# Reordered ScalarE and VectorE work at the end of the plain FFN tiles, with a split slot-release wait at the first product pair

A Trainium2 kernel in raw Bass, reviewed for correctness before it was run.

## The reference

~~~python
import jax, jax.numpy as jnp
from jax import lax
import numpy as np
D_MODEL = 1024
BATCH = 1
SEQ = 512
DEPTH = 1
D_FF = 2816
POOL_WIDTH = D_MODEL // 2
POOL_WINDOWS = (2, 4, 8, 16)
N_POOL_GROUPS = len(POOL_WINDOWS)
POOL_GROUP = POOL_WIDTH // N_POOL_GROUPS
HEAD_DIM = 64
N_HEADS = D_MODEL // HEAD_DIM
N_KV_HEADS = N_HEADS // 8
GQA_GROUP = N_HEADS // N_KV_HEADS
WINDOW = 128
BLOCK = 128
ATTN_WIDTH = N_HEADS * HEAD_DIM
KV_WIDTH = N_KV_HEADS * HEAD_DIM
N_BRANCHES = 2
IN_WIDTH = POOL_WIDTH + ATTN_WIDTH + 2 * KV_WIDTH + N_BRANCHES * D_MODEL
RMS_EPS = 1e-6
kernel_name = "hybrid_pool_swa_sink_macaron_layer"
def rmsnorm(x, g):
    xf = x.astype(jnp.float32)
    y = xf * lax.rsqrt(jnp.mean(xf * xf, axis=-1, keepdims=True) + RMS_EPS)
    return (y * g.astype(jnp.float32)).astype(x.dtype)
def swiglu(x, w_gate, w_up, w_down):
    return (jax.nn.silu(x @ w_gate) * (x @ w_up)) @ w_down
def causal_pool_mixer(xp, pool_w, pool_scale):
    B, S, P = xp.shape
    xf = xp.astype(jnp.float32)
    csum = jnp.concatenate([jnp.zeros((B, 1, P), jnp.float32), jnp.cumsum(xf, axis=1)], axis=1)
    t = jnp.arange(S)
    pooled = []
    for gi, w in enumerate(POOL_WINDOWS):
        cg = csum[..., gi * POOL_GROUP:(gi + 1) * POOL_GROUP]
        start = jnp.maximum(t + 1 - w, 0)
        window_sum = cg[:, 1:, :] - cg[:, start, :]
        count = jnp.minimum(t + 1, w).astype(jnp.float32)
        pooled.append(window_sum / count[None, :, None])
    pooled = (jnp.concatenate(pooled, axis=-1) - xf).astype(xp.dtype)
    pooled = pooled.reshape(B, S, N_POOL_GROUPS, POOL_GROUP)
    mixed = jnp.einsum('bsgc,gcd->bsgd', pooled, pool_w).reshape(B, S, P)
    return mixed * pool_scale
def sliding_window_sink_attention(q, k, v, q_norm, k_norm, sinks):
    B, S = q.shape[0], q.shape[1]
    nb = S // BLOCK
    q = rmsnorm(q, q_norm)
    k = rmsnorm(k, k_norm)
    qb = q.reshape(B, nb, BLOCK, N_KV_HEADS, GQA_GROUP, HEAD_DIM)
    kb = k.reshape(B, nb, BLOCK, N_KV_HEADS, HEAD_DIM)
    vb = v.reshape(B, nb, BLOCK, N_KV_HEADS, HEAD_DIM)
    pad = ((0, 0), (1, 0), (0, 0), (0, 0), (0, 0))
    kk = jnp.concatenate([jnp.pad(kb, pad)[:, :-1], kb], axis=2)
    vv = jnp.concatenate([jnp.pad(vb, pad)[:, :-1], vb], axis=2)
    scores = jnp.einsum('bnqhgd,bnkhd->bnhgqk', qb, kk).astype(jnp.float32) * (HEAD_DIM ** -0.5)
    qi = jnp.arange(BLOCK)[:, None]
    kj = jnp.arange(2 * BLOCK)[None, :] - BLOCK
    rel = qi - kj
    band = (rel >= 0) & (rel < WINDOW)
    in_seq = (jnp.arange(nb)[:, None, None] > 0) | (kj[None] >= 0)
    mask = band[None] & in_seq
    scores = jnp.where(mask[None, :, None, None], scores, jnp.finfo(jnp.float32).min)
    sink = jnp.broadcast_to(sinks.astype(jnp.float32).reshape(1, 1, N_KV_HEADS, GQA_GROUP, 1, 1),
                            scores.shape[:-1] + (1,))
    probs = jax.nn.softmax(jnp.concatenate([scores, sink], axis=-1), axis=-1)[..., :-1]
    out = jnp.einsum('bnhgqk,bnkhd->bnqhgd', probs.astype(vv.dtype), vv)
    return out.reshape(B, S, ATTN_WIDTH)
def setup_inputs(seed: int = 0) -> dict:
    key = jax.random.key(seed)
    ks = jax.random.split(key, 24)
    f32 = jnp.float32
    def nrm(k, shape, fan_in):
        return jax.random.normal(k, shape, f32) * (fan_in ** -0.5)
    def gain(k, shape):
        return jnp.ones(shape, f32) + 0.02 * jax.random.normal(k, shape, f32)
    return {
        "x": jax.random.normal(ks[0], (BATCH, SEQ, D_MODEL), f32),
        "ffn1_norm": gain(ks[1], (D_MODEL,)),
        "ffn1_w_gate": nrm(ks[2], (D_MODEL, D_FF), D_MODEL),
        "ffn1_w_up": nrm(ks[3], (D_MODEL, D_FF), D_MODEL),
        "ffn1_w_down": nrm(ks[4], (D_FF, D_MODEL), D_FF),
        "mix_norm": gain(ks[5], (D_MODEL,)),
        "w_in": nrm(ks[6], (D_MODEL, IN_WIDTH), D_MODEL),
        "pool_w": nrm(ks[7], (N_POOL_GROUPS, POOL_GROUP, POOL_GROUP), POOL_GROUP),
        "pool_scale": gain(ks[8], (POOL_WIDTH,)),
        "w_pool_out": nrm(ks[9], (POOL_WIDTH, D_MODEL), POOL_WIDTH),
        "q_norm": gain(ks[10], (HEAD_DIM,)),
        "k_norm": gain(ks[11], (HEAD_DIM,)),
        "sinks": 0.5 * jax.random.normal(ks[12], (N_HEADS,), f32),
        "w_attn_out": nrm(ks[13], (ATTN_WIDTH, D_MODEL), ATTN_WIDTH),
        "gate_bias": 0.01 * jax.random.normal(ks[14], (N_BRANCHES * D_MODEL,), f32),
        "w_out": nrm(ks[15], (D_MODEL, D_MODEL), D_MODEL),
        "ffn2_norm": gain(ks[16], (D_MODEL,)),
        "ffn2_w_gate": nrm(ks[17], (D_MODEL, D_FF), D_MODEL),
        "ffn2_w_up": nrm(ks[18], (D_MODEL, D_FF), D_MODEL),
        "ffn2_w_down": nrm(ks[19], (D_FF, D_MODEL), D_FF),
    }
def reference(x, ffn1_norm, ffn1_w_gate, ffn1_w_up, ffn1_w_down, mix_norm, w_in, pool_w,
              pool_scale, w_pool_out, q_norm, k_norm, sinks, w_attn_out, gate_bias, w_out,
              ffn2_norm, ffn2_w_gate, ffn2_w_up, ffn2_w_down):
    B, S, _ = x.shape
    h = x
    for _layer in range(DEPTH):
        h = h + 0.5 * swiglu(rmsnorm(h, ffn1_norm), ffn1_w_gate, ffn1_w_up, ffn1_w_down)
        u = rmsnorm(h, mix_norm)
        proj = u @ w_in
        o = 0
        xp = proj[..., o:o + POOL_WIDTH]; o += POOL_WIDTH
        q = proj[..., o:o + ATTN_WIDTH].reshape(B, S, N_HEADS, HEAD_DIM); o += ATTN_WIDTH
        k = proj[..., o:o + KV_WIDTH].reshape(B, S, N_KV_HEADS, HEAD_DIM); o += KV_WIDTH
        v = proj[..., o:o + KV_WIDTH].reshape(B, S, N_KV_HEADS, HEAD_DIM); o += KV_WIDTH
        gates = jax.nn.sigmoid(proj[..., o:o + N_BRANCHES * D_MODEL] + gate_bias)
        gate_pool = gates[..., :D_MODEL]
        gate_attn = gates[..., D_MODEL:]
        branch_pool = causal_pool_mixer(xp, pool_w, pool_scale) @ w_pool_out
        branch_attn = sliding_window_sink_attention(q, k, v, q_norm, k_norm, sinks) @ w_attn_out
        merged = gate_pool * branch_pool + gate_attn * branch_attn
        h = h + merged @ w_out
        h = h + 0.5 * swiglu(rmsnorm(h, ffn2_norm), ffn2_w_gate, ffn2_w_up, ffn2_w_down)
    return h
_drawn_inputs = setup_inputs
def setup_inputs(seed=0):
    import zlib
    import numpy as np
    out = dict(_drawn_inputs(seed))
    spreads = {}
    factors = {'ffn1_norm': 6.111,
     'mix_norm': 5.659,
     'pool_scale': 20.523,
     'q_norm': 45.022,
     'k_norm': 45.226,
     'sinks': 200.0,
     'gate_bias': 33.041,
     'ffn2_norm': 24.849}
    for name, (base, spread) in spreads.items():
        noise = np.random.default_rng([zlib.crc32(name.encode()), seed]).standard_normal(out[name].shape)
        drawn = base * np.exp(spread * noise) if base else spread * noise
        out[name] = __import__('jax').numpy.asarray(drawn.astype(out[name].dtype))
    for name, factor in factors.items():
        out[name] = (out[name] * factor).astype(out[name].dtype)
    return out
~~~

## The kernel before

This version passed the check below.

Parts that the change does not touch are left out, as marked.

~~~python
from contextlib import ExitStack
import numpy as np
import concourse.bass as bass
from concourse import mybir
F32 = mybir.dt.float32
F32R = mybir.dt.float32r
ALU = mybir.AluOpType
ACT = mybir.ActivationFunctionType
P = 128
TOK = 512
D = 1024
DT = D // P
FF = 2816
FT = FF // P
POOL_WINDOWS = (2, 4, 8, 16)
PG = len(POOL_WINDOWS)
PAD = max(POOL_WINDOWS)
HD = 64
KV = 2
QT = 8
BLK = 128
NB = TOK // BLK
EPS = 1e-6
MASKED = -1e30
SLOTS = 4
TILES = 8
UNIT = TILES * P
HALF = DT // 2
DOWN = FT * HALF // TILES
HT = TOK // 2
PLAIN = (6, 6)
PAIRS = tuple((FT - p) // 2 for p in PLAIN)
STEPS = 14
U_GU1 = 0
U_DN1 = U_GU1 + 2 * PLAIN[0]
U_POOL = U_DN1 + 2 * DOWN
U_K = U_POOL + PG
U_V = U_K + 1
U_Q = U_V + 1
U_PO = U_Q + QT
U_GATE = U_PO + PG
U_AO = U_GATE + 2 * DT
U_WO = U_AO + DT
U_GU2 = U_WO + DT
U_DN2 = U_GU2 + 2 * PLAIN[1]
UNITS = U_DN2 + 2 * DOWN
D_PAIRS = (2 * PLAIN[0], U_DN2 + 4 * PAIRS[0])
AHEAD = ((U_DN1, 0), (U_DN2, 4 * PAIRS[0]), (UNITS, 4 * (PAIRS[0] + PAIRS[1])))
X_PIECES = (0, 1, 2, 4, 6, DT)
QUARTERS = ((0, 0), (2, 0), (0, 1), (2, 1))
C_ONES, C_ID, C_HEADS, C_MASK, C_INV = 0, 128, 256, 384, 640
CONSTS = C_INV + PG * PAD
P_N1, P_MIX, P_N2, P_PSC, P_QN, P_KN, P_BIAS, P_SINK = 0, 8, 16, 24, 28, 29, 30, 46
PARAMS = 62
M_H = 16512
M_CONSTS = M_H + DT * TOK * 4
M_PARAMS = M_CONSTS + CONSTS * 4
M_BIAS = M_PARAMS + 256
M_RINV = M_BIAS + 64
M_GATE_W = M_RINV + TOK * 4
M_UP_S4 = M_GATE_W + 17 * 2048
M_RAW = M_UP_S4 + 4096
M_HIGH = M_RAW + SLOTS * UNIT * 4
M_STAGE = M_HIGH + SLOTS * UNIT * 4
M_MOVING = M_STAGE + 12288
M_HID = M_MOVING + 15 * 4096
M_HID_H = M_MOVING + 3 * 4096
M_LOW = M_STAGE + 6144
M_MIX = M_LOW + SLOTS * UNIT * 4
SUM_BANK = (3, 0, 3)
def plain_bank(f):
    return 2 * ((f + 2) % 4)
B21, B22, B11, B12 = range(4)
NT2, NT1, T3, T4 = range(4)
def layer_kernel(nc, x_in, consts_in, params_in, poolw_in, weights_in, out):
    ctx = ExitStack()
    with ctx:
        def put(name, shape, at, dt=F32):
            return nc.alloc_sbuf_tensor_at(name, shape, dt, offset=at)
        def sem(name):
            return ctx.enter_context(nc.semaphore(name))
# ... lines 82 to 97 left out
        head_cols = consts[:, C_HEADS:C_HEADS + P:HD]
        hid = put("hidden", [P, FT, TOK], M_HID)
        hid_l = put("hidden_low", [P, FT, TOK], M_HID, F32R)
        hid_h = put("hidden_high", [P, FT, TOK], M_HID_H, F32R)
# ... lines 102 to 181 left out
        psum = ctx.enter_context(nc.psum_tensor("psum", [P, 8, TOK], F32))
# ... lines 183 to 205 left out
        ffn1, ffn2 = [{name: sem(f"ffn{n}_{name}") for name in (
            "gate_scaled", "gate_tanh", "gate_silu", "up_scaled", "hidden", "hidden_high", "hidden_low",
            "down_tile")} for n in (1, 2)]
        u_scaled = sem("u_blocks_scaled")
# ... lines 210 to 400 left out
        def _(pe):
# ... lines 402 to 454 left out
            def plain(n, base, F):
# ... lines 456 to 462 left out
                else:
                    first_units(xh, xl)
                for f in range(2, PLAIN[n]):
                    k = f % 2
                    if f >= 4:
# ... lines 468 to 483 left out
            def pair(n, i, F):
# ... lines 485 to 491 left out
                def a11(k, w):
# ... lines 493 to 495 left out
                    else:
                        pe.wait_ge(F["up_scaled" if k else "gate_scaled"], PLAIN[n] - 3)
                    moving(1)
                    multiply(x + k, w["a_h"][:, one], w["a_l"][:, one], ub_h[:, B11], ub_l[:, B11], True)
                def a12(k, w):
                    if i:
                        pe.wait_ge(part_summed, 6 * g - 5 + k)
                    else:
                        pe.wait_ge(F["up_scaled" if k else "gate_scaled"], PLAIN[n] - 2)
                    moving(2)
                    multiply(2 + k, w["a_h"][:, two], w["a_l"][:, two], ub_h[:, B21], ub_l[:, B21], True)
                def s2(k, w):
                    pe.wait_ge(w["low"], 3 * g + 2)
                    pe.wait_ge(part_copied, 6 * g + 1 + k)
                    moving(3)
                    multiply(x + k, w["s2_h"], w["s2_l"], ts_h[:, NT2], ts_l[:, NT2], False)
                def s1(k, w):
                    pe.wait_ge(w["low"], 3 * g + 3)
                    if i:
                        pe.wait_ge(part_summed, 6 * g - 2 + 2 * k)
                    else:
                        pe.wait_ge(F["up_scaled" if k else "gate_scaled"], PLAIN[n])
                    moving(4)
                    multiply(6 + k, w["s31_h"][:, two], w["s31_l"][s][:, two], ts_h[:, NT1], ts_l[:, NT1], True)
                def s3(k, w):
                    pe.wait_ge(part_copied, 6 * g + 3 + 2 * k)
# ... lines 522 to 564 left out
            def ffn(n, base, F):
                plain(n, base, F)
                for i in range(PAIRS[n]):
                    pair(n, i, F)
                ffn_down(n, base + 2 * PLAIN[n], F)
            ffn(0, U_GU1, ffn1)
            def proj_bank(u):
# ... lines 572 to 688 left out
                for j in range(1, SLOTS):
                    step(nb, j)
                step(nb + 1, 0)
            for j in range(1, SLOTS):
                step(NB - 1, j)
            early, late = range(0, TILES // 2), range(TILES // 2, TILES)
            pe.wait_ge(masked, 16 * NB + 1)
            pe.wait_ge(attn_low, 8 * NB - 3)
            project(U_AO, 0, 4, oh, ol, tiles=early)
            turn(NB - 1, SLOTS - 1)
            project(U_AO + 1, 1, 5, oh, ol, tiles=early)
            weigh(NB - 1, SLOTS - 1)
            project(U_AO, 0, 4, oh, ol, tiles=range(TILES // 2, TILES - 2))
            pe.wait_ge(attn_low, 8 * NB + 1)
            project(U_AO, 0, 4, oh, ol, tiles=range(TILES - 2, TILES))
            project(U_AO + 1, 1, 5, oh, ol, tiles=late)
            project(U_AO + 2, 2, 6, oh, ol)
            project(U_AO + 3, 3, 7, oh, ol)
            for j in range(SLOTS):
                pe.wait_ge(attn_gated, j + 1)
                project(U_AO + SLOTS + j, j, 4 + j, oh, ol)
            for j in range(SLOTS):
                project(U_WO + j, j, j, mg_h, mg_l, merged_low if j == 0 else None)
            for j in range(SLOTS):
                pe.wait_ge(h_ready[2], j + 1)
                project(U_WO + SLOTS + j, j, j, mg_h, mg_l)
            ffn(1, U_GU2, ffn2)
        @block.scalar
        def _(act):
            def refill(u, s, i=0, first=False):
                if not first:
                    act.wait_ge(unit_used, u - SLOTS + 1)
                act.wait_ge(raw_landed[s], 16 * i)
                act.activation(high[:, s, :], raw[:, s, :], ACT.Copy).then_inc(high_done, 1)
            def next_unit(u0, i=0):
                refill(u0 + SLOTS + SLOTS * i, u0 % SLOTS, u0 // SLOTS + 2 + i)
            def scale_high(n, c):
                if n:
                    act.wait_ge(h_ready[n], c + 1)
                else:
                    act.wait_ge(x_landed[sum(c >= first for first in X_PIECES[1:])], 16)
                act.activation(u_of[n][0][:, bass.ds(c, 1), :], h[:, bass.ds(c, 1), :], ACT.Identity,
                               scale=at(gains[n], c)).then_inc(u_high[n], 1)
            def square(n, c, k):
                back = 5 if n == 0 else 2
                act.wait_ge(summed[n], c - back + 2 if k >= back else 1)
                act.activation(square_of(n, k), h[:, bass.ds(c, 1), :].rearrange("p a t -> p (a t)"),
                               ACT.Square).then_inc(squared[n], 1)
            def root(n):
                act.wait_ge(var_ready, n + 1)
                act.activation(sq[:, 1, :], sq[:, 0, :], ACT.Sqrt).then_inc(root_ready, 1)
            def gate_tanh_tile(f, F):
                k = f % 2
                act.wait_ge(F["gate_scaled"], f + 1)
                act.activation(th[:, k, :], gate_t[:, k, :], ACT.Tanh, scale=0.5).then_inc(F["gate_tanh"], 1)
            def block_high(n, b):
                act.wait_ge(u_scaled, DT * (n + 1))
                act.activation(ub_h[:, b], ub[:, b], ACT.Copy).then_inc(moving_high, 1)
            def sum_high(n, t, count):
                act.wait_ge(ts_summed, 4 * n + count)
                act.activation(ts_h[:, t], ts[:, t], ACT.Copy).then_inc(moving_high, 1)
            def high_a1(g, w):
                act.wait_ge(w["a_landed"], 16 * (g + 1))
                act.activation(w["a_h"][:, :], w["a"][:, :], ACT.Copy).then_inc(w["high"], 1)
            def high_s2(g, w):
                act.wait_ge(w["summed"], 2 * g + 1)
                act.activation(w["s2_h"][:, :], w["s2"][:, :], ACT.Copy).then_inc(w["high"], 1)
            def high_s31(g, w):
                act.wait_ge(w["s31_summed"][g % 2], 16 * (g // 2 + 1))
                act.activation(w["s31_h"][:, :], w["s31"][g % 2][:, :], ACT.Copy).then_inc(w["high"], 1)
            def high_late(g, w):
                act.wait_ge(w["summed"], 2 * g + 2)
                act.activation(w["s4_h"][:, :], w["s4"][g % 2][:, :], ACT.Copy).then_inc(w["high"], 1)
                act.wait_ge(w["a22_landed"], 16 * (g + 1))
                act.activation(w["a22_h"][:, :], w["a22"][:, :], ACT.Copy).then_inc(w["high"], 1)
            def copy_part(to, bank):
                act.activation(to, psum[:, bank, 0:HT], ACT.Copy).then_inc(part_copied, 1)
            def hidden_high(n, f, F):
                if f < PLAIN[n]:
                    act.wait_ge(F["hidden"], f + 1)
                else:
                    i, second = (f - PLAIN[n]) // 2, (f - PLAIN[n]) % 2
                    act.wait_ge(pair_hidden, 3 * (first_pair(n) + i) + (3 if second else 1))
                act.activation(hid_h[:, f, :], hid[:, f, :], ACT.Copy).then_inc(F["hidden_high"], 1)
            def plain(n, base, F):
                g = first_pair(n)
                if n:
                    next_unit(base)
                    next_unit(base + 1)
                else:
                    next_unit(base + 1)
                    next_unit(base + 2)
                    next_unit(base + 3)
                gate_tanh_tile(0, F)
                next_unit(base + (2 if n else 4))
                for b in (B11, B21, B22):
                    block_high(n, b)
                if n:
                    next_unit(base + 3)
                gate_tanh_tile(1, F)
                next_unit(base + (4 if n else 5))
                for t, count in ((NT2, 2), (NT1, 2), (T3, 3), (T4, 4)):
                    sum_high(n, t, count)
                next_unit(base + (5 if n else 6))
                gate_tanh_tile(2, F)
                next_unit(base + (6 if n else 7))
                high_a1(g, gate_w)
                if n:
                    next_unit(base + 7)
                gate_tanh_tile(3, F)
                high_s2(g, gate_w)
                high_s31(g, gate_w)
                gate_tanh_tile(4, F)
                high_a1(g, up_w)
                gate_tanh_tile(5, F)
                high_s2(g, up_w)
                high_s31(g, up_w)
            def pair(n, i, base, F):
                g = first_pair(n) + i
                x = 4 * ((i + PAIRS[n]) % 2)
                more = i + 1 < PAIRS[n]
                left, right = slice(0, HT), slice(HT, TOK)
                act.wait_ge(product, done(n, i, 0))
                if i:
                    act.wait_ge(pair_hidden, 3 * g - 2)
                else:
                    act.wait_ge(F["hidden"], PLAIN[n])
                copy_part(gate_t[:, 0, left], x)
                if i:
                    act.wait_ge(product, done(n, i - 1, 12))
                high_late(g, gate_w)
                act.wait_ge(product, done(n, i, 2))
                copy_part(up[:, 0, left], x + 1)
                if i:
                    act.wait_ge(product, done(n, i - 1, 13))
                else:
                    act.wait_ge(unit_used, base + 2 * PLAIN[n])
                high_late(g, up_w)
                act.wait_ge(product, done(n, i, 4))
                copy_part(gate_t[:, 0, right], x)
                act.wait_ge(product, done(n, i, 5))
                if i:
                    act.wait_ge(pair_hidden, 3 * g)
                copy_part(gate_t[:, 1, right], 6)
                if more:
                    high_a1(g + 1, gate_w)
                act.wait_ge(product, done(n, i, 6))
                copy_part(up[:, 0, right], x + 1)
                act.wait_ge(product, done(n, i, 7))
                copy_part(up[:, 1, right], 7)
                if more:
                    high_a1(g + 1, up_w)
                    high_s2(g + 1, gate_w)
                    act.wait_ge(product, done(n, i, 8))
                    high_s31(g + 1, gate_w)
                else:
                    refill(base + 2 * PLAIN[n], 0, U_DN1 // SLOTS + 1 if not n else U_DN2 // SLOTS + 1, first=True)
                    for f in range(4):
                        hidden_high(n, f, F)
                act.wait_ge(part_summed, 6 * g + 4)
                if i:
                    act.wait_ge(pair_silu, 3 * g)
                act.activation(th[:, 0, :], gate_t[:, 0, :], ACT.Tanh, scale=0.5).then_inc(pair_tanh, 1)
                if more:
                    high_s2(g + 1, up_w)
                    act.wait_ge(product, done(n, i, 10))
                    high_s31(g + 1, up_w)
                else:
                    hidden_high(n, 4, F)
                    hidden_high(n, 5, F)
                act.activation(th[:, 1, right], gate_t[:, 1, right], ACT.Tanh, scale=-0.5).then_inc(pair_tanh, 1)
                act.wait_ge(product, done(n, i, 12))
                act.activation(th[:, 1, left], psum[:, x, left], ACT.Tanh, scale=-0.5).then_inc(pair_tanh, 1)
            def ffn_up(n, base, F):
                plain(n, base, F)
                for i in range(PAIRS[n]):
                    pair(n, i, base, F)
            def hidden_down(n, base, F):
                b = base + 2 * PLAIN[n]
                act.wait_ge(product, done(n, PAIRS[n] - 1, 10))
                refill(b + 1, 1, (b + 1) // SLOTS + 1, first=True)
                hidden_high(n, 6, F)
                hidden_high(n, 7, F)
                act.wait_ge(product, done(n, PAIRS[n] - 1, 13))
                refill(b + 2, 2, (b + 2) // SLOTS + 1, first=True)
                hidden_high(n, 8, F)
                hidden_high(n, 9, F)
                refill(b + 3, 3, (b + 3) // SLOTS + 1, first=True)
                for c2 in range(DOWN):
                    for f in range(2 * c2 + 10, min(2 * c2 + 12, FT)):
                        hidden_high(n, f, F)
                    if c2 < DOWN - 1:
                        next_unit(b + c2)
            def down_half(b, n, half):
                if half:
                    for u in range(b, b + DOWN - 1):
                        if u + SLOTS < UNITS:
                            next_unit(u)
                if n:
                    for j in range(HALF):
                        scale_high(n, HALF * half + j)
                if b + 10 + SLOTS < UNITS:
                    next_unit(b + 10)
                if n:
                    for j in range(HALF):
                        c = HALF * half + j
                        square(n, c, c)
            act.wait_ge(params_landed, 16)
            act.activation(half_bias[:, :], params[:, P_BIAS:P_BIAS + 2 * DT], ACT.Copy, scale=0.5).then_inc(init_done, 1)
            def quarter(i):
                u, cols = QUARTERS[i][0], slice(QUARTERS[i][1] * 2 * P, (QUARTERS[i][1] + 1) * 2 * P)
                act.wait_ge(quarter_landed[i], 16)
                act.activation(high[:, u:u + 2, cols], raw[:, u:u + 2, cols], ACT.Copy).then_inc(quarter_high, 1)
            def second_half(u):
                act.wait_ge(raw_landed[u], 16)
                act.activation(high[:, u, UNIT // 2:UNIT], raw[:, u, UNIT // 2:UNIT], ACT.Copy).then_inc(high_done, 1)
            scale_high(0, 0)
            quarter(0)
            scale_high(0, 1)
            quarter(1)
            scale_high(0, 2)
            scale_high(0, 3)
            quarter(2)
            quarter(3)
            scale_high(0, 4)
            scale_high(0, 5)
            second_half(0)
            scale_high(0, 6)
            scale_high(0, 7)
            for u in range(1, SLOTS):
                second_half(u)
            for c in range(DT):
                square(0, c, c)
            next_unit(U_GU1)
            root(0)
            ffn_up(0, U_GU1, ffn1)
            hidden_down(0, U_GU1, ffn1)
            down_half(U_DN1, 1, 0)
            down_half(U_DN1 + DOWN, 1, 1)
            def stage_qk(nb):
                if not (isinstance(nb, int) and nb == 0):
                    act.wait_ge(scored, 4 * nb)
                act.activation(qs_h[:, :, :], q[:, :, bass.ds(nb * BLK, BLK)], ACT.Identity,
                               scale=params[:, P_QN:P_QN + 1]).then_inc(q_block_high, 1)
                act.activation(ks_h[:, :], kn[:, bass.ds(nb * BLK, 2 * BLK)], ACT.Copy).then_inc(k_block_high, 1)
            def stage_v(nb):
                if not (isinstance(nb, int) and nb == 0):
                    act.wait_ge(weighed, 4 * nb)
                act.activation(vs_h[:, :, :], vtok[:, bass.ds(nb, 2), :], ACT.Copy).then_inc(v_block_high, 1)
            def pooled_part(g):
                act.wait_ge(pooled_ready, g + 1)
                act.activation(pl_h[:, g, :], pooled[:, :], ACT.Copy).then_inc(pooled_high, 1)
            def mixed_part(g):
                act.wait_ge(mixed_done, g + 1)
# ... lines 943 to 1061 left out
        def _(pool):
# ... lines 1063 to 1077 left out
            def ffn(n, base, first):
                for u in range(base + first, base + 2 * PLAIN[n]):
                    low_part(u, u % SLOTS, raw_low)
                    if u == base + (4 if n else 7):
# ... lines 1082 to 1085 left out
                for i in range(PAIRS[n]):
                    late_lows(first_pair(n) + i, gate_w)
                    late_lows(first_pair(n) + i, up_w)
                    if i + 2 < PAIRS[n]:
                        add_units(n, i + 2, 0, gate_w)
                        add_units(n, i + 2, 1, up_w)
                b = base + 2 * PLAIN[n]
                for u in range(b, b + 2 * DOWN):
                    low_part(u, u % SLOTS, raw_low)
# ... lines 1095 to 1131 left out
            for j in range(1, SLOTS):
                step(NB - 1, j)
            for u in range(U_AO + SLOTS, U_GU2):
                low_part(u, u % SLOTS)
            ffn(1, U_GU2, 0)
        @block.vector
        def _(dve):
            steps = [0]
            def then(ins):
                steps[0] += 1
                ins.then_inc(link, 1)
                dve.wait_ge(link, steps[0])
            def tile(t, c):
                return t[:, bass.ds(c, 1), :].rearrange("p a t -> p (a t)")
            def clear_sum(n):
                dve.memset(acc[:, :], 0.0).then_inc(summed[n], 1)
            def scale_low(n, c):
                dve.wait_ge(u_high[n], c + 1)
                hi, lo = u_of[n]
                dve.scalar_tensor_tensor(out=tile(lo, c), in0=tile(h, c), scalar=at(gains[n], c), in1=tile(hi, c),
                                         op0=ALU.mult, op1=ALU.subtract).then_inc(u_low[n], 1)
            def add_square(n, c, k):
                dve.wait_ge(squared[n], c + 1)
                dve.wait_ge(summed[n], c + 1)
                dve.tensor_tensor(acc[:, :], acc[:, :], square_of(n, k), ALU.add).then_inc(summed[n], 1)
            def residual(n, c, bank, scale, done):
                dve.scalar_tensor_tensor(out=tile(h, c), in0=psum[:, bank, :], scalar=scale, in1=tile(h, c),
                                         op0=ALU.mult, op1=ALU.add).then_inc(done, 1)
            def newton(y, v, t):
                then(dve.tensor_tensor(t, y, y, ALU.mult))
                then(dve.tensor_tensor(t, t, v, ALU.mult))
                then(dve.tensor_scalar(t, t, -0.5, 1.5, ALU.mult, ALU.add))
            def norm_factor(n):
                dve.wait_ge(ss_ready, n + 1)
                dve.tensor_scalar(sq[:, 0, :], psum[:, SUM_BANK[n], :], 1.0 / D, EPS, ALU.mult, ALU.add
                                  ).then_inc(var_ready, 1)
                dve.wait_ge(root_ready, n + 1)
                then(dve.reciprocal(rinv[:, :], sq[:, 1, :]))
                newton(rinv[:, :], sq[:, 0, :], acc[:, :])
                then(dve.tensor_tensor(rinv[:, :], rinv[:, :], acc[:, :], ALU.mult))
            def plain_scaled(base, f, F):
                k, bank = f % 2, plain_bank(f)
                dve.wait_ge(unit_used, base + 2 * f + 1)
                dve.tensor_tensor(gate_t[:, k, :], psum[:, bank, :], rinv[:, :], ALU.mult
                                  ).then_inc(F["gate_scaled"], 1)
                dve.wait_ge(unit_used, base + 2 * f + 2)
                dve.tensor_tensor(up[:, k, :], psum[:, bank + 1, :], rinv[:, :], ALU.mult).then_inc(F["up_scaled"], 1)
            def plain_hidden(f, F):
                k = f % 2
                gt_, t, v = gate_t[:, k, :], th[:, k, :], up[:, k, :]
                dve.wait_ge(F["gate_tanh"], f + 1)
                dve.scalar_tensor_tensor(out=gt_, in0=t, scalar=1.0, in1=gt_, op0=ALU.add, op1=ALU.mult
                                         ).then_inc(F["gate_silu"], 1)
                dve.wait_ge(F["gate_silu"], f + 1)
                dve.wait_ge(F["up_scaled"], f + 1)
                dve.tensor_tensor(hid[:, f, :], v, gt_, ALU.mult).then_inc(F["hidden"], 1)
            def scale_blocks(n):
                for c in range(DT):
                    kh, kt = c // HALF, c % HALF
                    dve.scalar_tensor_tensor(
                        out=ub[:, 2 - 2 * kh:4 - 2 * kh, kt, :], in0=h[:, c, :].rearrange("p (a t) -> p a t", a=2),
                        scalar=at(gains[2 * n], c), in1=rinv[:, :].rearrange("p (a t) -> p a t", a=2),
                        op0=ALU.mult, op1=ALU.mult).then_inc(u_scaled, 1)
            def sum_blocks(n):
                dve.wait_ge(u_scaled, DT * (n + 1))
                dve.tensor_tensor(ts[:, NT1], ub[:, B11], ub[:, B12], ALU.subtract).then_inc(ts_summed, 1)
                dve.wait_ge(ts_summed, 4 * n + 1)
                dve.scalar_tensor_tensor(out=ts[:, NT2], in0=ts[:, NT1], scalar=-1.0, in1=ub[:, B22],
                                         op0=ALU.mult, op1=ALU.subtract).then_inc(ts_summed, 1)
                dve.tensor_tensor(ts[:, T3], ub[:, B22], ub[:, B12], ALU.subtract).then_inc(ts_summed, 1)
                dve.wait_ge(ts_summed, 4 * n + 2)
                dve.scalar_tensor_tensor(out=ts[:, T4], in0=ts[:, NT2], scalar=-1.0, in1=ub[:, B21],
                                         op0=ALU.mult, op1=ALU.subtract).then_inc(ts_summed, 1)
            def block_low(n, b, count):
                dve.wait_ge(moving_high, 7 * n + count)
                dve.tensor_tensor(ub_l[:, b], ub[:, b], ub_h[:, b], ALU.subtract).then_inc(moving_low, 1)
            def sum_low(n, t, count):
                dve.wait_ge(moving_high, 7 * n + count)
                dve.tensor_tensor(ts_l[:, t], ts[:, t], ts_h[:, t], ALU.subtract).then_inc(moving_low, 1)
            def weight_sums(g, w):
                dve.wait_ge(w["a_landed"], 16 * (g + 1))
                dve.wait_ge(w["s31_summed"][g % 2], 16 * (g // 2 + 1))
                s1 = w["s31"][g % 2][:, UNIT // 2:UNIT]
                dve.tensor_tensor(w["s2"][:, :], s1, w["a"][:, 0:UNIT // 2], ALU.add).then_inc(w["summed"], 1)
                dve.wait_ge(w["summed"], 2 * g + 1)
                dve.tensor_tensor(w["s4"][g % 2][:, :], w["s2"][:, :], w["a"][:, UNIT // 2:UNIT], ALU.add
                                  ).then_inc(w["summed"], 1)
            def low_a1(g, w):
                dve.wait_ge(w["high"], 5 * g + 1)
                dve.wait_ge(w["summed"], 2 * g + 2)
                dve.tensor_tensor(w["a_l"][:, :], w["a"][:, :], w["a_h"][:, :], ALU.subtract).then_inc(w["low"], 1)
            def low_s2(g, w):
                dve.wait_ge(w["high"], 5 * g + 2)
                dve.tensor_tensor(w["s2_l"][:, :], w["s2"][:, :], w["s2_h"][:, :], ALU.subtract).then_inc(w["low"], 1)
            def low_s31(g, w):
                dve.wait_ge(w["high"], 5 * g + 3)
                dve.tensor_tensor(w["s31_l"][g % 2][:, :], w["s31"][g % 2][:, :], w["s31_h"][:, :],
                                  ALU.subtract).then_inc(w["low"], 1)
            def plain(n, base, F):
                g = first_pair(n)
                plain_scaled(base, 0, F)
                scale_blocks(n)
                plain_hidden(0, F)
                plain_scaled(base, 1, F)
                plain_hidden(1, F)
                sum_blocks(n)
                plain_scaled(base, 2, F)
                plain_hidden(2, F)
                block_low(n, B11, 1)
                block_low(n, B21, 2)
                sum_low(n, NT2, 4)
                sum_low(n, NT1, 5)
                plain_scaled(base, 3, F)
                plain_hidden(3, F)
                weight_sums(g, gate_w)
                low_a1(g, gate_w)
                sum_low(n, T3, 6)
                block_low(n, B22, 3)
                sum_low(n, T4, 7)
                plain_scaled(base, 4, F)
                plain_hidden(4, F)
                low_s2(g, gate_w)
                low_s31(g, gate_w)
                plain_scaled(base, 5, F)
                weight_sums(g, up_w)
                low_a1(g, up_w)
                plain_hidden(5, F)
                low_s2(g, up_w)
                low_s31(g, up_w)
            def hidden_low(f, F):
                dve.wait_ge(F["hidden_high"], f + 1)
                dve.tensor_tensor(hid_l[:, f, :], hid[:, f, :], hid_h[:, f, :], ALU.subtract
                                  ).then_inc(F["hidden_low"], 1)
            left, right = slice(0, HT), slice(HT, TOK)
            def second_tile(n, i):
                g = first_pair(n) + i
                x = 4 * ((i + PAIRS[n]) % 2)
                f = PLAIN[n] + 2 * i + 1
                dve.wait_ge(pair_tanh, 3 * g + 2)
                dve.scalar_tensor_tensor(out=gate_t[:, 1, right], in0=th[:, 1, right], scalar=1.0,
                                         in1=gate_t[:, 1, right], op0=ALU.add, op1=ALU.mult).then_inc(pair_silu, 1)
                dve.wait_ge(pair_silu, 3 * g + 2)
                dve.wait_ge(part_summed, 6 * g + 5)
                dve.tensor_tensor(hid[:, f, right], gate_t[:, 1, right], up[:, 1, right], ALU.mult
                                  ).then_inc(pair_hidden, 1)
                dve.wait_ge(pair_tanh, 3 * g + 3)
                dve.scalar_tensor_tensor(out=gate_t[:, 1, left], in0=th[:, 1, left], scalar=1.0,
                                         in1=psum[:, x, left], op0=ALU.add, op1=ALU.mult).then_inc(pair_silu, 1)
                dve.wait_ge(pair_silu, 3 * g + 3)
                dve.wait_ge(product, done(n, i, 13))
                dve.tensor_tensor(hid[:, f, left], psum[:, x + 1, left], gate_t[:, 1, left], ALU.mult
                                  ).then_inc(pair_hidden, 1)
            def pair(n, i, F):
                g = first_pair(n) + i
                x = 4 * ((i + PAIRS[n]) % 2)
                f = PLAIN[n] + 2 * i
                more = i + 1 < PAIRS[n]
                def add_part(to, bank, pos, copied):
                    dve.wait_ge(product, done(n, i, pos))
                    dve.wait_ge(part_copied, 6 * g + copied)
                    dve.tensor_tensor(to, psum[:, bank, left], to, ALU.add).then_inc(part_summed, 1)
                if i:
                    second_tile(n, i - 1)
                add_part(gate_t[:, 0, left], 2, 1, 1)
                add_part(up[:, 0, left], 3, 3, 2)
                if more:
                    dve.wait_ge(product, done(n, i, 4))
                    weight_sums(g + 1, gate_w)
                    low_a1(g + 1, gate_w)
                    dve.wait_ge(product, done(n, i, 6))
                    weight_sums(g + 1, up_w)
                    low_a1(g + 1, up_w)
                    low_s2(g + 1, gate_w)
                add_part(gate_t[:, 1, right], x, 8, 4)
                if more:
                    low_s31(g + 1, gate_w)
                else:
                    hidden_low(0, F)
                    hidden_low(1, F)
                add_part(gate_t[:, 0, right], 6, 9, 3)
                add_part(up[:, 1, right], x + 1, 10, 6)
                add_part(up[:, 0, right], 7, 11, 5)
                if more:
                    low_s2(g + 1, up_w)
                    low_s31(g + 1, up_w)
                dve.wait_ge(pair_tanh, 3 * g + 1)
                dve.scalar_tensor_tensor(out=gate_t[:, 0, :], in0=th[:, 0, :], scalar=1.0, in1=gate_t[:, 0, :],
                                         op0=ALU.add, op1=ALU.mult).then_inc(pair_silu, 1)
                dve.wait_ge(pair_silu, 3 * g + 1)
                dve.wait_ge(part_summed, 6 * g + 6)
                dve.tensor_tensor(hid[:, f, :], gate_t[:, 0, :], up[:, 0, :], ALU.mult).then_inc(pair_hidden, 1)
            def ffn_up(n, base, F):
                plain(n, base, F)
                for i in range(PAIRS[n]):
                    pair(n, i, F)
                for f in range(2, 6):
                    hidden_low(f, F)
                second_tile(n, PAIRS[n] - 1)
                for f in range(6, FT):
                    hidden_low(f, F)
            def down_half(b, F, half, n):
                def res(j):
                    if j < HALF - 1:
                        dve.wait_ge(F["down_tile"], (HALF - 1) * half + j + 1)
                    else:
                        dve.wait_ge(unit_used, b + DOWN)
                    residual(n, HALF * half + j, HALF * half + j, 0.25, h_ready[n] if n else final_ready)
                def lowp(j):
                    scale_low(n, HALF * half + j)
                if not n:
                    for j in range(HALF):
                        res(j)
                    return
                res(0)
                res(1)
                lowp(0)
                res(2)
                lowp(1)
                res(3)
                lowp(2)
                lowp(3)
                for j in range(HALF):
                    c = HALF * half + j
                    add_square(n, c, c)
            clear_sum(0)
            dve.wait_ge(params_landed, 16)
            def quarter(i):
                u, cols = QUARTERS[i][0], slice(QUARTERS[i][1] * 2 * P, (QUARTERS[i][1] + 1) * 2 * P)
                dve.wait_ge(quarter_high, i + 1)
                dve.tensor_tensor(raw_low[:, u:u + 2, cols], raw[:, u:u + 2, cols], high[:, u:u + 2, cols],
                                  ALU.subtract).then_inc(quarter_low, 1)
            def second_half(u):
                part = slice(UNIT // 2, UNIT)
                dve.wait_ge(high_done, u + 1)
                dve.tensor_tensor(raw_low[:, u, part], raw[:, u, part], high[:, u, part], ALU.subtract
                                  ).then_inc(quarter_low, 1)
            scale_low(0, 0)
            quarter(0)
            scale_low(0, 1)
# ... lines 1371 to 1614 left out
def kernel(**inputs):
# ... lines 1616 to 1622 left out
    params = np.concatenate([
        cols(w["ffn1_norm"]), cols(w["mix_norm"]), cols(w["ffn2_norm"]), cols(w["pool_scale"]),
        np.tile(w["q_norm"], KV)[:, None], np.tile(w["k_norm"], KV)[:, None],
# ... lines 1626 to 1634 left out
    args = [nc.dram_tensor(f"{n}_dram", a.shape, F32, kind="ExternalInput").ap() for n, a in arrays.items()]
    args.append(nc.dram_tensor("out_dram", (P, DT, TOK), F32, kind="ExternalOutput").ap())
# ... lines 1637 to 1641 left out
~~~

## The change

The change shortens the hand-over from the six plain gate/up tiles of each FFN to the block-product pairs. ScalarE runs the tanh of tile 4 and the high part of the up weights earlier. VectorE forms the up-weight sums and first low parts before tile 5, and takes the low parts of T3, B22 and T4 last, since the tensor engine needs those latest. The first copy of pair 0 now waits only for the plain tile that used slot 0, and the slot-1 copy waits for the last plain tile.

~~~diff
--- before.py
+++ after.py
@@ -795,12 +795,12 @@
                 high_a1(g, gate_w)
                 if n:
                     next_unit(base + 7)
                 gate_tanh_tile(3, F)
+                gate_tanh_tile(4, F)
+                high_a1(g, up_w)
                 high_s2(g, gate_w)
                 high_s31(g, gate_w)
-                gate_tanh_tile(4, F)
-                high_a1(g, up_w)
                 gate_tanh_tile(5, F)
                 high_s2(g, up_w)
                 high_s31(g, up_w)
             def pair(n, i, base, F):
@@ -811,9 +811,9 @@
                 act.wait_ge(product, done(n, i, 0))
                 if i:
                     act.wait_ge(pair_hidden, 3 * g - 2)
                 else:
-                    act.wait_ge(F["hidden"], PLAIN[n])
+                    act.wait_ge(F["hidden"], PLAIN[n] - 1)
                 copy_part(gate_t[:, 0, left], x)
                 if i:
                     act.wait_ge(product, done(n, i - 1, 12))
                 high_late(g, gate_w)
@@ -828,8 +828,10 @@
                 copy_part(gate_t[:, 0, right], x)
                 act.wait_ge(product, done(n, i, 5))
                 if i:
                     act.wait_ge(pair_hidden, 3 * g)
+                else:
+                    act.wait_ge(F["hidden"], PLAIN[n])
                 copy_part(gate_t[:, 1, right], 6)
                 if more:
                     high_a1(g + 1, gate_w)
                 act.wait_ge(product, done(n, i, 6))
@@ -1238,27 +1240,27 @@
                 plain_scaled(base, 2, F)
                 plain_hidden(2, F)
                 block_low(n, B11, 1)
                 block_low(n, B21, 2)
-                sum_low(n, NT2, 4)
-                sum_low(n, NT1, 5)
                 plain_scaled(base, 3, F)
                 plain_hidden(3, F)
                 weight_sums(g, gate_w)
                 low_a1(g, gate_w)
+                plain_scaled(base, 4, F)
+                plain_hidden(4, F)
+                weight_sums(g, up_w)
+                low_a1(g, up_w)
+                sum_low(n, NT2, 4)
+                low_s2(g, gate_w)
+                sum_low(n, NT1, 5)
+                low_s31(g, gate_w)
+                plain_scaled(base, 5, F)
+                low_s2(g, up_w)
+                plain_hidden(5, F)
+                low_s31(g, up_w)
                 sum_low(n, T3, 6)
                 block_low(n, B22, 3)
                 sum_low(n, T4, 7)
-                plain_scaled(base, 4, F)
-                plain_hidden(4, F)
-                low_s2(g, gate_w)
-                low_s31(g, gate_w)
-                plain_scaled(base, 5, F)
-                weight_sums(g, up_w)
-                low_a1(g, up_w)
-                plain_hidden(5, F)
-                low_s2(g, up_w)
-                low_s31(g, up_w)
             def hidden_low(f, F):
                 dve.wait_ge(F["hidden_high"], f + 1)
                 dve.tensor_tensor(hid_l[:, f, :], hid[:, f, :], hid_h[:, f, :], ALU.subtract
                                   ).then_inc(F["hidden_low"], 1)
~~~

## The check

The check is the build for the chip, then a run in the instruction-level simulator with its race detector on. The run must end, and the outputs must be finite and agree with the reference within bounds. The ways it can end:

A. it passes
B. a data race: two accesses to the same memory (SBUF, PSUM or DRAM) that nothing orders, a PSUM bank conflict among them
C. a semaphore race: a wait that different increments can meet, or an increment or clear that is not ordered with a wait and can change what the wait sees
D. deadlock or hang: instructions wait on each other for ever, whether the build finds the cycle, the simulator stops, or the run times out
E. NaN or inf turns up in an output or on the way
F. wrong values: finite, but they differ from the reference by more than the check allows
G. a read of memory that was never written or still holds another tile's data, or an access out of bounds
H. the build refuses the kernel: no space, an operand or instruction that the hardware rules do not allow, or a check of the builder such as low-precision accumulation
I. the chip stops the program with an error

## The review, before the run

**Stage slots `gate_t`, `up`, `th`.** Plain tile f uses slot f % 2, so slot 0 is last used by tile 4 and slot 1 by tile 5.
- `F["hidden"]` rises once per tile in order. The wait for `PLAIN[n] - 1` = 5 therefore covers `gate_t[:, 0, left]`, `up[:, 0, left]` and `gate_t[:, 0, right]`.
- The wait for 6 stands before `copy_part(gate_t[:, 1, right], 6)` and, in program order, before `up[:, 1, right]`. Safe.
- `gate_tanh_tile(4)` overwrites `th[:, 0]`. `gate_scaled` 5 follows `plain_hidden(2)`, which waited on `gate_silu`. Safe. Tile 5 against tile 3 holds the same way.

**Counted semaphores.**
- `moving_low` still rises in the order B11, B21, NT2, NT1, T3, B22, T4, so `moving(1)` to `moving(4)` keep their meaning.
- `moving_high` is untouched, so the counts 4, 5, 6, 3 and 7 still fit.
- Per weight set, `high` still goes a1, s2, s31 and `low` goes a1, s2, s31. `low_a1` still waits for `summed` 2g+2 before `a` is replaced.

**PSUM.** `plain_bank` gives 4, 6, 0, 2, 4, 6. Pair 0 has x = 0. Its a11 waits for scaled count 3, a12 for 4 and s1 for 6. Of these three, the later `plain_scaled(5)` only delays s1. Safe.

**Deadlock.**
- VectorE now needs up `a_landed`, `s31_summed` and `high_a1(up)` before `plain_scaled(5)`.
- ScalarE reaches `high_a1(up)` after tanh 4, which needs only `gate_scaled` 5.
- Tile 5's matmuls reuse tile 1's banks and do not need `plain_scaled(5)`, so `unit_used` can still reach base+12. No cycle found.

**Up-weight buffers against the last plain units (least trust).**
- A weight set needs 17 blocks of 2048 bytes with the low parts in place: a 2, a_h 2, s2 1, s2_h 1, s31 4, s31_h 2, s4 2, s4_h 1, a22 1, a22_h 1. The gate set gets exactly `17 * 2048`.
- The up set has only `M_UP_S4` (two blocks) of its own. `M_HID` plus 11 × 4096 bytes ends at 228544, just under the 224 KiB per partition that the Trainium skill's SBUF page gives. The other 15 blocks must therefore lie in the 16 blocks of `M_RAW` and `M_HIGH`, on top of the plain unit slots. `act.wait_ge(unit_used, base + 2 * PLAIN[n])` before `high_late(g, up_w)` points the same way.
- Units base+8 to base+11 fill slots 0 to 3. These come free at `unit_used` base+9, +10, +11 and +12.
- Before the change, `weight_sums(g, up_w)` followed `plain_scaled(base, 5, F)`, whose second wait is base+12. All four slots were free when `w["s2"]` was written. Through `summed`, `high_s2(up)` and `high_s31(up)` inherited that guarantee.
- Now it follows `plain_scaled(base, 4, F)`, so the direct guarantee is only base+10. Slots 2 and 3 may still be read by the tile-5 matmuls, or be receiving Pool's in-place low part. ScalarE's `high_s2(up)` has base+11 from tanh 5.
- The refill waits hint at the layout: slot 1 after product 10, slots 2 and 3 after product 13. A natural packing is a in raw 0, the two s31 buffers in two raw slots, and s2 with a22 in raw 2 or 3.
- In that case the s2 write is unordered with the tensor engine's read of unit base+10 or base+11. It is safe only if the up `a` or `s31` load already waits for that later unit. Neither the load waits nor the offsets are shown.

**Numerics and shapes.** The arithmetic is the same and no operand changes. The moved low parts still read finished highs.

The doubt is the lost base+12 ordering in front of the up set's s2 write.

Chances: A 37, B 49, C 2, D 5, E 1, F 4, G 1, H 1, I 0.

Forecast: B

## The result

The version failed with a data race.

~~~text
RaceCondition: Single-core race (core 0)
WRITE(up_s2_100) without proper synchronization with prior op READ(w_low_in_place_55) which is PE instruction #244, but this WRITE is only synchronized with PE instructions through #241.
Prior Instruction I-898 :  PE Matmult out=[dt.float32@psum_set+3072:[[4096, 128], [1, 512]]] in=[dt.float32r@ffn_u_high_64_set:[[4096, 128], [1, 512]], dt.float32r@w_low_in_place_55_set+2048:[[4096, 128], [1, 128]]] start_tensor_calc=False stop_tensor_calc=False tile_size=(128, 128) tile_position=(0, 0) 
Current Instruction I-9231 : DVE TensorTensor wait:S[up_s31_summed0]>=16 out=[dt.float32@up_s2_100_set:[[512, 128], [1, 512]]] in=[dt.float32@up_s31_0_96_set+512:[[1024, 128], [1, 512]], dt.float32@up_a1_94_set:[[1024, 128], [1, 512]]] op=AluOpType.add  update:S[up_s2_s4_summed]++1
~~~

## The repair

A later version passed the same check. Against the failing version:

~~~diff
--- before.py
+++ after.py
@@ -1241,18 +1241,19 @@
                 plain_hidden(2, F)
                 block_low(n, B11, 1)
                 block_low(n, B21, 2)
                 plain_scaled(base, 3, F)
                 plain_hidden(3, F)
                 weight_sums(g, gate_w)
                 low_a1(g, gate_w)
                 plain_scaled(base, 4, F)
                 plain_hidden(4, F)
+                dve.wait_ge(unit_used, base + 2 * PLAIN[n] - 1)
                 weight_sums(g, up_w)
                 low_a1(g, up_w)
                 sum_low(n, NT2, 4)
                 low_s2(g, gate_w)
                 sum_low(n, NT1, 5)
                 low_s31(g, gate_w)
                 plain_scaled(base, 5, F)
                 low_s2(g, up_w)
                 plain_hidden(5, F)
~~~

## Why

**The fault.** The change moves `weight_sums(g, up_w)` from behind `plain_scaled(base, 5, F)` to behind `plain_scaled(base, 4, F)` and `plain_hidden(4, F)`. Its first instruction writes `w["s2"]`, and for the up set that buffer shares memory with a plain weight slot. The overlap of `up_s2_100` with `w_low_in_place_55` in the message shows this. The code prints no offset for it.

Before the change, VectorE had already passed the second wait of `plain_scaled(base, 5, F)`: `dve.wait_ge(unit_used, base + 2 * f + 2)`, which is base+12 for f = 5. All twelve plain units had been consumed. After the change the last such wait is that of f = 4, base+10. Only units base+0 to base+9 are known to be finished.

**Placing the message.**
- The writer waits for `up_s31_summed0` to reach 16. The code waits for `16 * (g // 2 + 1)` on index `g % 2`, so g = 0. This is the first FFN, where base is `U_GU1 = 0`.
- The access patterns count elements: `up_s31_0_96_set+512` is `UNIT // 2`. The PE operand at +2048 in rows of 4096 is therefore slot 2 (2048 / `UNIT`), at the start of its first tile.
- The output at +3072 is bank 6 (3072 / 512). `plain_bank(f)` gives 6 for f = 1 and f = 5. Their gate units, 2 and 10, both use slot 2.
- Unit 2 is covered by the wait for 10, so the unordered read belongs to unit 10, the gate half of tile 5.
- PE is covered through #241 and the read is #244. That fits ten finished units with the next one under way. The number of matmuls per unit is not shown.

The message also answers the question about loads. The write waits on `up_s31_summed0`, and earlier on `a_landed`, yet PE is still covered only through #241. Neither load brings an order behind unit 10.

**The repair.** The single added line is `dve.wait_ge(unit_used, base + 2 * PLAIN[n] - 1)`, which waits for base+11. PE must have finished unit base+10, the reader of slot 2, before `s2` is written. This cures the race and does not merely hide it, because `unit_used` is PE's own progress count. The same count already lets VectorE read the finished PSUM banks in `plain_scaled`. It is one unit looser than the old order, base+12, and the passing run shows that to be enough for this check. It is also the value at which `plain_scaled(base, 5, F)` first waits, so the up sums still move ahead of scaling the up half of tile 5.

**Unrelated lines.** The repair leaves every other changed line alone, and the result passes. These lines are therefore not at fault:
- the earlier `gate_tanh_tile(4, F)` and `high_a1(g, up_w)` on ScalarE;
- the `F["hidden"]` wait split between `PLAIN[n] - 1` and `PLAIN[n]`;
- the moved `sum_low` and `block_low` calls.

**Not settled.** The full placement of the up buffers is not shown. The message names a single race. The second FFN runs the same code with `U_GU2` = 84, also a multiple of 4, so the same overlap is expected there. That was not run in the failing version.

## On a chip

Yes, harm is possible. The Trainium skill's Architecture page says engines run in parallel and are ordered only by semaphores, so VectorE could overwrite slot 2 with up-weight sums while TensorE still reads low parts there, and the gate of tile 5 would silently come out wrong. How often the timing would allow this is not shown, since no run on a chip is given.

## The review in hindsight

The review named the fault and the letter. The deciding step was to ask what the old position of `weight_sums(g, up_w)` had guaranteed: "Before the change, `weight_sums(g, up_w)` followed `plain_scaled(base, 5, F)`, whose second wait is base+12." It then put numbers on the new position: "the direct guarantee is only base+10." The message agrees, with an unordered read in slot 2 by unit 10.

The offsets of the up set were left out, so the overlap had to be derived. Counting 17 blocks per weight set against the two at `M_UP_S4`, with memory full to 228544 bytes, led to `M_RAW` and `M_HIGH`. The message bears this out: `up_s2_100` lies on `w_low_in_place_55`.

The review left the slot open between 2 and 3, and it could not tell whether the `a` or `s31` load carried the order. Both facts sit in lines that are not shown, so holding 37 for a pass was reasonable. No real flaw in the argument shows.

## What to carry to other kernels

When an instruction is moved ahead of a wait, list every buffer that the wait protected by program order alone, not only the data it names. Here the wait in `plain_scaled(base, 5, F)` looked like a guard for a PSUM bank, but it also kept a write off a weight slot that shared memory with `s2`. Work out the semaphore value known at the new position and compare it with the last accesses, reads and writes by every engine, of the memory being written. If it falls short of one of them and nothing else orders that access, such as a load's own wait, an order is missing there: here it was the read of unit base+10, which the repair covers by waiting for base+11. Check also that any added wait can still be met without a cycle.
